# A change to a kernel

A Trainium2 kernel in raw Bass. Each change is traced through the code before it is run; then its result is given, and at the end why.

## The inputs

From the reference program:

~~~python
D_MODEL = 1024
BATCH = 1
SEQ = 256
DEPTH = 1
DEC_BATCH = 8
DEC_SEQ = 1
PAST_LEN = 2048
PAGE_SIZE = 128
D_CONV = D_MODEL // 2
CONV_GROUPS = 4
CONV_WIDTH = 3
D_REC = D_MODEL // 2
N_REC_HEADS = 4
HEAD_K = D_REC // N_REC_HEADS
HEAD_V = D_REC // N_REC_HEADS
D_MIX = D_CONV + D_REC
CHUNK = 64
N_META = 16
N_EXPERTS = 32
TOP_K = 4
D_FF = D_MODEL
SWIGLU_LIMIT = 7.0
SWIGLU_ALPHA = 1.702
EPS = 1e-5
SPLIT_SIZES = (D_CONV, D_CONV, D_CONV, D_REC, D_REC, D_REC, D_REC)
SPLIT_POINTS = tuple(int(p) for p in np.cumsum(SPLIT_SIZES)[:-1])
D_IN = sum(SPLIT_SIZES)
kernel_name = "hymba_conv_hgrn2_moe_step"
_drawn_inputs = setup_inputs
def setup_inputs(seed: int = 0) -> dict:
    key = jax.random.key(seed)
    ks = jax.random.split(key, 20)
    f32 = jnp.float32
    nrm = lambda k, shape, s: jax.random.normal(k, shape, f32) * s
    return {
        "x_prompt": nrm(ks[0], (BATCH, SEQ, D_MODEL), 1.0),
        "x_sample": nrm(ks[1], (DEC_BATCH, DEC_SEQ, D_MODEL), 1.0),
        "state_conv": nrm(ks[2], (DEPTH, DEC_BATCH, CONV_WIDTH - 1, D_CONV), 1.0),
        "state_rec": nrm(ks[3], (DEPTH, DEC_BATCH, N_REC_HEADS, HEAD_K, HEAD_V), 0.5),
        "meta_tokens": nrm(ks[4], (N_META, D_MODEL), 1.0),
        "norm_mix": 1.0 + nrm(ks[5], (DEPTH, D_MODEL), 0.02),
        "w_in": nrm(ks[6], (DEPTH, D_MODEL, D_IN), D_MODEL ** -0.5),
        "conv_w": nrm(ks[7], (DEPTH, CONV_WIDTH, D_CONV), CONV_WIDTH ** -0.5),
        "rec_lower_bound": nrm(ks[8], (DEPTH + 1, D_REC), 0.1),
        "rec_norm": 1.0 + nrm(ks[9], (DEPTH, D_REC), 0.02),
        "w_out": nrm(ks[10], (DEPTH, D_MIX, D_MODEL), D_MIX ** -0.5),
        "norm_ffn": 1.0 + nrm(ks[11], (DEPTH, D_MODEL), 0.02),
        "router_w": nrm(ks[12], (DEPTH, D_MODEL, N_EXPERTS), D_MODEL ** -0.5),
        "router_b": nrm(ks[13], (DEPTH, N_EXPERTS), 0.01),
        "expert_w1": nrm(ks[14], (DEPTH, N_EXPERTS, D_MODEL, 2 * D_FF), D_MODEL ** -0.5),
        "expert_b1": nrm(ks[15], (DEPTH, N_EXPERTS, 2 * D_FF), 0.01),
        "expert_w2": nrm(ks[16], (DEPTH, N_EXPERTS, D_FF, D_MODEL), D_FF ** -0.5),
        "expert_b2": nrm(ks[17], (DEPTH, N_EXPERTS, D_MODEL), 0.01),
        "norm_final": 1.0 + nrm(ks[18], (D_MODEL,), 0.02),
    }
def setup_inputs(seed=0):
    import zlib
    import numpy as np
    out = dict(_drawn_inputs(seed))
    spreads = {}
    factors = {'rec_norm': 2.934,
     'expert_b1': 8.0,
     'expert_b2': 8.0,
     'norm_final': 8.447,
     'router_b': 3.802}
    for name, (base, spread) in spreads.items():
        noise = np.random.default_rng([zlib.crc32(name.encode()), seed]).standard_normal(out[name].shape)
        drawn = base * np.exp(spread * noise) if base else spread * noise
        out[name] = __import__('jax').numpy.asarray(drawn.astype(out[name].dtype))
    for name, factor in factors.items():
        out[name] = (out[name] * factor).astype(out[name].dtype)
    return out
~~~

## The kernel

This version passes the check below. Parts that the changes do not touch are left out, as marked.

~~~python
import concourse.bass as bass
from concourse import mybir
from contextlib import ExitStack
F32 = mybir.dt.float32
BF16 = mybir.dt.bfloat16
U32 = mybir.dt.uint32
I32 = mybir.dt.int32
ALU = mybir.AluOpType
ACT = mybir.ActivationFunctionType
AX = mybir.AxisListType
P = 128
D = 1024
KT = D // P
HALF = D // 2
# ... lines 15 to 23 left out
CAP = 64
# ... lines 25 to 27 left out
PLACES = [0, 1, 2, 3, 8, 4, 9, 5, 6, 7, 10]
SLOTS = len(PLACES)
# ... lines 30 to 37 left out
BG, CG, HV, QG, FX, IV, OG = range(7)
# ... lines 39 to 44 left out
def build_step(nc, x_prompt, x_sample, state_conv, state_rec, meta_tokens, norm_mix, w_in, conv_w,
# ... lines 46 to 49 left out
    with ctx:
# ... lines 51 to 192 left out
        xgT3 = cut(xg, P)
# ... lines 194 to 201 left out
        ps = ctx.enter_context(nc.psum_tensor("ps", [P, 8, 512], F32))
# ... lines 203 to 217 left out
        ring_in = [sem(f"ring_in{t}") for t in range(SLOTS)]
        b1_in, b1_step, w_half = sem("b1_in"), sem("b1_step"), sem("w_half")
# ... lines 220 to 241 left out
        mix_ps, h_sb, h_sq, hrec_sb, hT_ps, hT_act, hT_dve, logitT_ps = [
            sem(n) for n in ("mix_ps", "h_sb", "h_sq", "hrec_sb", "hT_ps", "hT_act", "hT_dve",
# ... lines 244 to 253 left out
        a_ps, w_used, glu_sb, sig_sb, lin_sb, gl_sb, act_sb, actT_ps, actT_sb, y_sb = [
            sem(n) for n in ("a_ps", "w_used", "glu_sb", "sig_sb", "lin_sb", "gl_sb", "act_sb",
                             "actT_ps", "actT_sb", "y_sb")]
# ... lines 257 to 291 left out
        def wout_at(k, half, at=slice(0, 512)):
# ... lines 293 to 296 left out
        def run_passes(eng, first, later, again=None):
            asked = []
            def ask():
                eng.wait_ge(count_step, 2)
                asked.append(eng.value_load(maxcount_i[0:1, 0:1], min_val=0, max_val=NT))
            first(0, ask)
# ... lines 303 to 309 left out
        def first_pairs(eng, body, start, ask):
            for p in range(start, PAIRS):
                if p == PAIRS - 2:
                    ask()
                body(0, p, p == PAIRS - 1)
        def later_pairs(eng, c, body, start):
            with eng.Fori(start, PAIRS - 1) as p:
                body(c, p, False)
            body(c, PAIRS - 1, True)
        END = [(0, 0), (1, 0), (2, 0), (0, 1), (1, 1)]
        SUMS, RECIPS = len(END), 5
        def num(c, p):
# ... lines 322 to 328 stand in the diff
            return WIDE_AT <= g < WIDE_END and g % LOADS < 8
        def place_of(g):
            if g < WIDE_AT:
                return PLACES[g % SLOTS]
            p, j = g // LOADS, g % LOADS
            if is_wide(g):
                turn, side = 4 * (j // 8) + 2 * (j // 4) + j % 2, j // 2 % 2
            else:
                turn, side = j // 2, j % 2
            return DOUBLES[((p - WIDE_FROM) * (LOADS // 2) + turn) % len(DOUBLES)][side]
        def signal_of(g):
            return place_of(g - 2) if is_wide(g) and g % 4 >= 2 else place_of(g)
        totals = {place: 0 for place in range(SLOTS)}
        held_by = {}
        COUNT, FREED = {}, {}
        for g in range(PAIRS * LOADS):
            if not (is_wide(g) and g % 4 >= 2):
                totals[place_of(g)] += 16 * PIECES.get(g, 1)
            COUNT[g] = totals[signal_of(g)]
            FREED[g] = held_by.get(place_of(g), -1) + 1
            held_by[place_of(g)] = g
        FIRST_TOTAL = dict(totals)
        def landed(eng, c, p, j):
            if isinstance(c, int):
                g = p * LOADS + j
                eng.wait_ge(ring_in[signal_of(g)], COUNT[g])
                if g == SLOTS + 2:
                    eng.wait_ge(half_in[0], 16)
                return place_of(g)
# ... lines 358 to 360 left out
            eng.wait_ge(ring_in[place], (c * PAIRS + p - PAIRS) * (16 * uses) + (FIRST_TOTAL[place] + 16 * nth + 16))
            return place
        @block.sync
        def _(sp):
# ... lines 365 to 391 left out
            def load(g):
                p, j = g // LOADS, g % LOADS
                load_unit(place_of(g), j, 2 * p + j % 2)
# ... lines 395 to 397 left out
            def load_wide(g):
                p, j = g // LOADS, g % LOADS
                place = place_of(g)
                both = ring[:, place:place + 2, :].rearrange("p s n -> p (s n)")
                sp.dma_start(cut(both, 2 * D), w1_v[2 * p + j % 2, j // 4]).then_inc(ring_in[place], 16)
            def load_unit(place, j, e):
                if j < 8:
                    sp.dma_start(cut(ring[:, place, :], 2 * D), w1_rows(e, j)).then_inc(ring_in[place], 16)
                else:
                    sp.dma_start(cut(ring[:, place, :], D), w2_v[e, (j - 8) // 2]).then_inc(ring_in[place], 16)
            def load_half(g, half, signal):
                p, j = g // LOADS, g % LOADS
                e = 2 * p + j % 2
                to = ring[:, place_of(g), 2048 * half:2048 * half + 2048]
                if j < 8:
                    sp.dma_start(to, w1_rows(e, j)[:, half]).then_inc(signal, 16)
                else:
                    sp.dma_start(cut(to, D), w2_v[e, (j - 8) // 2, :, 2 * half:2 * half + 2]).then_inc(signal, 16)
            def load_quarter(g, half, quarter):
                p, j = g // LOADS, g % LOADS
                e = 2 * p + j % 2
                at = 2048 * half + 1024 * quarter
                to = ring[:, place_of(g), at:at + 1024]
                if j < 8:
                    part = w1_rows(e, j)[:, half, 1024 * quarter:1024 * quarter + 1024]
                else:
                    part = w2_v[e, (j - 8) // 2, :, 2 * half + quarter]
                sp.dma_start(to, part).then_inc(ring_in[place_of(g)], 16)
            sp.wait_ge(og_ps, 3)
            load(0)
# ... lines 428 to 431 left out
            load(1)
# ... lines 433 to 436 left out
            load_half(2, 0, ring_in[place_of(2)])
            load_half(SLOTS + 2, 1, half_in[0])
            sp.wait_ge(score_sb, len(SCORES))
            sp.wait_ge(nconv_step, 1)
            load(4)
            sp.wait_ge(os_ps, HEADS)
            sp.wait_ge(state_out, 16 * HEADS)
            load(5)
# ... lines 445 to 447 left out
            load(6)
            sp.wait_ge(cg_ps, 4)
            load(3)
            sp.wait_ge(yrec_sb, 3)
            load(8)
            sp.wait_ge(mixc_ps, 3)
            load(7)
            sp.wait_ge(mix_ps, 4)
            load_half(9, 0, ring_in[place_of(9)])
            sp.wait_ge(mix_ps, 6)
            load_half(9, 1, ring_in[place_of(9)])
            sp.dma_start(w_late, w1_rows(0, 2)[:, 1]).then_inc(ring_in[place_of(2)], 16)
            sp.wait_ge(conv_out, 32)
            sp.wait_ge(logitT_ps, 2)
            load(10)
            def load_first_pass():
                for half in range(2):
                    for quarter in range(2):
                        for e in range(2):
                            if (half, quarter) == (1, 1):
                                sp.wait_ge(w_used, e + 1)
                            else:
                                sp.wait_ge(w_half, 4 * half + 2 * quarter + e + 1)
                            load_quarter(SLOTS + e, half, quarter)
                for half in range(2):
                    for e in range(2):
                        g = SLOTS + 2 + e
                        if (e, half) == (0, 1):
                            continue
                        if half:
                            sp.wait_ge(w_used, g - SLOTS + 1)
# ... lines 479 to 486 stand in the diff
                    for j in (0, 1, 4, 5):
                        g = p * LOADS + j
                        sp.wait_ge(w_used, max(FREED[g], FREED[g + 2]))
                        load_wide(g)
                    for j in range(8, LOADS):
                        sp.wait_ge(w_used, FREED[p * LOADS + j])
                        load(p * LOADS + j)
                for g in range(WIDE_END, in_pieces):
                    sp.wait_ge(w_used, FREED[g])
                    load(g)
                for g0 in range(in_pieces, PAIRS * LOADS, 2):
                    for g in (g0, g0 + 1):
                        sp.wait_ge(w_used, FREED[g])
                        load_half(g, 0, ring_in[place_of(g)])
                    if g0 < PAIRS * LOADS - 2:
                        for g in (g0, g0 + 1):
                            load_half(g, 1, half_in[(g0 - in_pieces) // 2])
                for t, signal in ((2, half_in[2]), (3, step_in)):
                    for e in range(2):
                        sp.dma_start(ring[:, place_of(PAIRS * LOADS - 2 + e), t * D:(t + 1) * D],
                                     w2_v[E - 2 + e, 1, :, t]).then_inc(signal, 16)
            def load_later(c, p, last):
                for j in range(LOADS):
                    place = LATER_PLACES[j]
                    users = [m for m in range(LOADS) if LATER_PLACES[m] == place]
                    if j == users[0]:
                        sp.wait_ge(w_used, (c * PAIRS + p - 1) * LOADS + users[-1] + 1)
                    else:
                        sp.wait_ge(w_used, (c * PAIRS + p) * LOADS + users[0] + 1)
                    load_unit(place, j, p * 2 + j % 2)
            def load_end(c):
                sp.wait_ge(w_used, (c * PAIRS + PAIRS - 1) * LOADS + 2)
# ... lines 519 to 525 left out
            def store_first():
                for nth, (i, at) in ((1, (0, slice(0, HALF))), (3, (1, slice(HALF, D))), (4, (0, slice(HALF, D)))):
# ... lines 528 to 532 left out
            def store_rows(c):
                for n, (i, half) in enumerate(((0, 0), (0, 1), (1, 0), (1, 1))):
                    at = slice(half * HALF, (half + 1) * HALF)
# ... lines 536 to 539 left out
            def first_pass(c, ask):
                load_first_pass()
                ask()
# ... lines 543 to 556 left out
        def _(pool):
# ... lines 558 to 593 left out
            for u in range(4):
                steps = slice(2 * u, 2 * u + 2)
# ... lines 596 to 598 left out
            for part in range(3):
                pool.dma_start(b1_raw[32 * part:32 * part + 32, :], expert_b1[0]).then_inc(b1_in, 16)
# ... lines 601 to 640 left out
        def _(act):
# ... lines 642 to 660 left out
            act.activation(gmix, ps[:, 7, 0:8], ACT.Copy).then_inc(front_act, 1)
# ... lines 662 to 688 left out
            act.activation(b1_parts[0:96, :], b1_raw[0:96, :], ACT.Copy).then_inc(b1_step, 1)
            def copy_q(h):
# ... lines 691 to 693 left out
                act.activation(qS3[:, h, S0C:32], ps[:, Q_BANKS[h], S0C:32], ACT.Copy).then_inc(q_sb, 1)
# ... lines 695 to 700 left out
            def exps(n):
                c, l = STEPS[n]
                act.wait_ge(diff_sb, n + 1)
                for half in range(2):
                    part = ex3[:, n % 2].rearrange("p (m a i) -> p m a i", a=2, i=1 << l)[:, :, half]
                    last = act.activation(part, part, ACT.Exp, scale=(-1.0, 1.0)[half])
# ... lines 707 to 711 left out
            act.activation(b1_parts[64:96, :], b1_raw[64:96, :], ACT.Copy).then_inc(b1_step, 1)
            copy_q(3)
            for what, a in SCHEDULE:
                if what == "rows" and a[0] == IV and (a[2] or a[1] == 2):
                    i = a[1]
                    act.wait_ge(iv_ps, i + 1)
                    act.activation(vtok3[:, i, 0:WIDE[i]], ps[:, 5 + i, 0:WIDE[i]], ACT.Copy).then_inc(v_sb, 1)
# ... lines 719 to 725 left out
                if what == "proj" and a[0] == BG:
# ... lines 727 to 730 left out
                    act.activation(ctmp[:, S0C:TOK], ps[:, 5, S0C:TOK], ACT.Copy).then_inc(bg_sb, 1)
                if what == "b1":
                    act.activation(b1_parts[32:64, :], b1_raw[32:64, :], ACT.Copy).then_inc(b1_step, 1)
                if what == "vdiag":
                    act.wait_ge(front_sb, OWN_SB)
                    act.wait_ge(v_sb, 3)
                    for b in range(NS):
                        last = act.activation(vdiag[:, b * P:(b + 1) * P], vtok3[:, 2, 0:P], ACT.Copy, scale=own[:, b:b + 1])
                    last.then_inc(vdiag_sb, 1)
                if what == "s0":
                    act.wait_ge(s0_in, 16 * HEADS)
                    act.wait_ge(prep_sb, FS_DONE)
                    for b in range(NS):
                        last = act.activation(s0[:, a, b], s0[:, a, b], ACT.Copy, scale=fS3[:, a, b:b + 1])
                    last.then_inc(s0f_sb, 1)
                if what == "khat":
                    for c in range(2):
                        act.wait_ge(khatT_ps, c + 1)
                        act.activation(kk3[:, c], ps[:, c, :], ACT.Copy).then_inc(khatT_sb, 1)
                    act.wait_ge(khatT_ps, 3)
                    act.activation(kk3[:, 2, 0:P], ps[:, 4, 0:P], ACT.Copy)
                    act.activation(kk_meta[:, 0:P], ps[:, 4, 0:P], ACT.Copy, scale=meta_row).then_inc(khatT_sb, 1)
# ... lines 753 to 762 left out
            act.wait_ge(mix_ps, 1)
            for g in range(1, 4):
                act.activation(hs_parts[g - 1], ps[32 * g:32 * g + NS, 2, :], ACT.Copy).then_inc(hs_sb, 1)
# ... lines 766 to 770 left out
            act.wait_ge(h_sb, 1)
# ... lines 772 to 776 left out
            act.activation(in_unit(hnS[0:NS, :]), by_unit(h3[0:NS, 2]), ACT.Copy,
                           scale=hrstd[0:NS, 2:3]).then_inc(hi_sb, 1)
            act.wait_ge(hT_ps, 1)
            act.activation(held_s, ps[:, 3, 0:KT * NS], ACT.Copy)
            act.activation(hT3[:, :, 0:NS], ps[:, 3, 0:KT * NS].rearrange("p (t b) -> p t b", t=KT), ACT.Copy)\
                .then_inc(hT_act, 1)
            act.wait_ge(h_sb, 3)
# ... lines 784 to 787 left out
            act.activation(hT3[:, 0:4, NS:NS + P], ps[:, 0, :].rearrange("p (t b) -> p t b", t=4), ACT.Copy).then_inc(hT_act, 1)
            act.wait_ge(hrec_sb, 2)
            act.activation(in_unit(rows3[:, 0]), by_unit(h3[:, 0]), ACT.Copy, scale=hrstd[:, 0:1]).then_inc(rows_sb, 1)
            act.wait_ge(logitT_ps, 1)
            act.activation(logitT[:, 0:P + NS], ps[:, 2, 0:P + NS], ACT.Copy).then_inc(hT_act, 1)
            act.wait_ge(pool_parts, 2)
            act.activation(mid_s[0:NS, :], rest_s, ACT.Copy).then_inc(mid_sb, 1)
            act.wait_ge(h_sb, 4)
            act.activation(junk, h3[:, 1, 0:HALF], ACT.Square, accum_out=hssq_left).then_inc(h_sq, 1)
            act.wait_ge(hT_ps, 3)
            act.activation(hT3[:, 0:4, P + NS:NT], ps[:, 1, :].rearrange("p (t b) -> p t b", t=4), ACT.Copy)\
                .then_inc(hT_act, 1)
            act.wait_ge(h_sb, 6)
            act.wait_ge(h_sq, 3)
            act.activation(junk, h3[:, 1, HALF:D], ACT.Square, accum_out=hssq[:, 1:2]).then_inc(h_sq, 1)
            act.wait_ge(h_sq, 4)
            act.wait_ge(hrec_sb, 3)
            root_of(3, 1, hbias)
# ... lines 806 to 818 stand in the diff
                    at = slice(half * HALF, (half + 1) * HALF)
                    act.activation(sig[:, at], glu[:, at], ACT.Sigmoid, scale=ALPHA).then_inc(sig_sb, 1)
                def copy_act(half):
                    act.wait_ge(actT_ps, n * 2 + half + 1)
                    act.activation(actT3[:, 4 * half:4 * half + 4],
                                   ps[:, 6 + half, :].rearrange("p (t s) -> p t s", t=4), ACT.Copy)\
                        .then_inc(actT_sb, 1)
                act.wait_ge(ohgT_ps, n + 1)
                act.activation(ohgT[:, 0:NT], ps[:, 4, 0:NT], ACT.Copy).then_inc(ohgT_sb, 1)
                if last:
                    sigmoid(0)
                    copy_act(0)
# ... lines 831 to 836 stand in the diff
                    copy_xgT(n + 1, 0)
                    copy_act(0)
                    copy_xgT(n + 1, 1)
                    copy_act(1)
                for half in range(2):
                    at = slice(half * HALF, (half + 1) * HALF)
                    if half == 0:
                        act.wait_ge(b_ps, n + 1)
                    else:
                        act.wait_ge(w_used, n * LOADS + LOADS)
                    act.activation(ysb[:, at], psY[:, at], ACT.Copy).then_inc(y_sb, 1)
            def finish(c, first=False):
                def square(n):
                    i, half = END[n]
                    at = slice(half * HALF, (half + 1) * HALF)
# ... lines 852 to 867 left out
                if first:
                    act.wait_ge(fmul_sb, 1)
                    act.wait_ge(fbias_sb, 4)
                    act.activation(fin3[:, 1, 0:HALF], fin3[:, 1, 0:HALF], ACT.Copy,
                                   scale=frstd[:, 1:2]).then_inc(fleft_sb, 1)
                    act.wait_ge(fleft_sb, 1)
                    act.dma_start(y_prompt[0, P:2 * P, 0:HALF], fin3[:, 1, 0:HALF]).then_inc(out_done, 16)
# ... lines 875 to 878 left out
            def first_pass(c, ask):
                act.wait_ge(gffn_in, 16)
                act.wait_ge(xgT_ps, 1)
                for t in range(4):
                    moved = act.activation(xgT3[:, t], ps[:, 6, t * P:(t + 1) * P], ACT.Copy,
                                           scale=gffn_q[:, t:t + 1])
                    if t < 3:
                        moved.then_inc(xgT0_act, 1)
                moved.then_inc(xgT_sb, 2)
                act.wait_ge(gate_step, 1)
# ... lines 889 to 895 stand in the diff
                    copy_xgT(c * PAIRS, half)
                later_pairs(act, c, pair, 0)
                finish(c)
            run_passes(act, first_pass, later_pass)
        @block.vector
        def _(dve):
# ... lines 902 to 932 left out
            dve.tensor_tensor(xr3[:, :, 0:P0C], ps[:, 4, 0:KT * P0C].rearrange("p (t b) -> p t b", t=KT),
                              bcast(gmix.unsqueeze(2), [P, KT, P0C]), ALU.mult).then_inc(front_sb, 1)
# ... lines 935 to 992 left out
            def weigh(n):
                c, l = STEPS[n]
                split = lambda ap, half: ap.rearrange("p (m a i) -> p m a i", a=2, i=1 << l)[:, :, half]
# ... lines 996 to 1010 left out
            dve.tensor_tensor(router3, router3, bcast(gffn.unsqueeze(2), [P, KT, E]), ALU.mult).then_inc(prep_sb, 1)
# ... lines 1012 to 1014 left out
            for what, a in SCHEDULE:
# ... lines 1016 to 1081 left out
                if what == "outer":
                    dve.wait_ge(outer_ps, a + 1)
                    for bank, (h, n) in zip(OUTER_BANKS, ROUNDS[a]):
                        dve.wait_ge(s0f_sb, h + 1)
                        half = s0[:, h, 4 * n:4 * n + 4]
                        dve.tensor_tensor(half, half, ps[:, bank, :].rearrange("p (b v) -> p b v", v=P), ALU.add)\
# ... lines 1088 to 1141 left out
            def add_mix(i, half):
                at = slice(half * HALF, (half + 1) * HALF)
                dve.wait_ge(mix_ps, 2 + 2 * i + half)
                dve.tensor_tensor(h3[:, i, at], h3[:, i, at], ps[:, (6, 4)[i] + half, :], ALU.add).then_inc(h_sb, 1)
            def right_quarter(quarter):
                return slice(quarter * HALF // 2, (quarter + 1) * HALF // 2)
            def add_right(quarter):
                right = h3[:, 1, HALF:D][:, right_quarter(quarter)]
                dve.wait_ge(mix_ps, 5 + quarter)
                dve.tensor_tensor(right, right, ps[:, RIGHT_BANKS[quarter], 0:HALF // 2], ALU.add).then_inc(h_sb, 1)
            def turned_right(quarter):
                dve.wait_ge(hT_ps, 4 + quarter)
                dve.tensor_copy(hT3[:, 4 + 2 * quarter:6 + 2 * quarter, P + NS:NT],
                                ps[:, 3, right_quarter(quarter)].rearrange("p (t b) -> p t b", t=2)).then_inc(hT_dve, 1)
            def mark(ins):
                linked[0] += 1
                ins.then_inc(dve_link, 1)
            def scores_of(i, bank):
                r = [P, P, COPIES][i]
                return dve.scalar_tensor_tensor(logits3[0:r, i], ps[0:r, bank, 96 + i * E:96 + (i + 1) * E],
                                                hrstd[0:r, i:i + 1], rb[0:r], ALU.mult, ALU.add)
            def best_of(i):
                r = [P, P, COPIES][i]
# ... lines 1165 to 1176 left out
            def places(tiles, bank, nth):
                dve.wait_ge(pos_ps, nth)
                link(dve.tensor_tensor(posm3[:, tiles], cut(ps[:, bank, 192:192 + 3 * E], E)[:, tiles],
# ... lines 1180 to 1192 left out
            dve.wait_ge(mix_ps, 1)
            left, right = h3[0:NS, 2, 0:HALF], h3[0:NS, 2, HALF:D]
# ... lines 1195 to 1199 left out
            dve.tensor_tensor(right, right, hs_parts[2], ALU.add).then_inc(h_sb, 1)
# ... lines 1201 to 1205 left out
            dve.tensor_copy(hT3[:, 4:8, NS:NS + P], ps[:, 1, :].rearrange("p (t b) -> p t b", t=4)).then_inc(hT_dve, 1)
# ... lines 1207 to 1219 left out
            hot_tiles(slice(0, 1), 0).then_inc(oh0_sb, 1)
            hot_samples(0)
            choose(0).then_inc(oh_sb, 1)
            dve.wait_ge(pool_parts, 3)
            dve.tensor_copy(hnS[32:32 + NS, :], mid_s[0:NS, :])
# ... lines 1225 to 1234 stand in the diff
            dve.tensor_copy(logitT[:, P + NS:NT], ps[:, 2, P + NS:NT]).then_inc(hT_dve, 1)
            dve.wait_ge(logit_ps, 2)
            link(scores_of(1, 4))
            link(best_of(1))
            link(best_at(1))
# ... lines 1240 to 1262 left out
            def finish(c, first=False):
                def add(n):
# ... lines 1265 to 1269 left out
                    at = slice(half * HALF, (half + 1) * HALF)
# ... lines 1271 to 1275 left out
                def final(i, half):
                    at = slice(half * HALF, (half + 1) * HALF)
# ... lines 1278 to 1282 left out
                if first:
                    dve.wait_ge(end_added, 2)
                    dve.tensor_tensor(fin3[:, 1, 0:HALF], h3[:, 1, 0:HALF], gfin[:, 0:HALF], ALU.mult).then_inc(fmul_sb, 1)
# ... lines 1286 to 1293 left out
                if not first:
                    final(0, 1)
                recip(1)
                if not first:
# ... lines 1298 to 1301 left out
                if first:
                    final(1, 1)
                    final(0, 1)
            def pair(c, p, last, adds=True, first=False):
                n = num(c, p)
                if not first:
# ... lines 1308 to 1313 left out
                if not first:
                    dve.wait_ge(y_sb, n * 2)
                halves = [slice(half * HALF, (half + 1) * HALF) for half in range(2)]
                def clip(half):
# ... lines 1318 to 1320 left out
                    else:
                        dve.wait_ge(w_used, n * LOADS + 8)
# ... lines 1323 to 1331 left out
                    dve.wait_ge(gl_sb, n * 2 + half + 1)
                    dve.tensor_scalar(sig[:, at], psA[:, half * D + 1:(half + 1) * D:2], -LIMIT, LIMIT, ALU.max,
                                      ALU.min).then_inc(lin_sb, 1)
                def act(half):
                    at = halves[half]
# ... lines 1337 to 1343 stand in the diff
                        linear(half)
                        act(half)
                else:
                    clip(0)
                    clip(1)
                    gate(0)
# ... lines 1350 to 1354 left out
            def first_pass(c, ask):
                dve.wait_ge(gffn_in, 16)
                dve.wait_ge(xgT_ps, 2)
                for q in range(4):
                    dve.tensor_scalar(xgT3[:, 4 + q], ps[:, 7, q * P:(q + 1) * P], gffn_q[:, 4 + q:5 + q],
# ... lines 1360 to 1370 left out
                dve.wait_ge(w_used, 3)
# ... lines 1372 to 1383 left out
                pair(c, 0, False, adds=False, first=True)
                first_pairs(dve, pair, 1, ask)
                finish(c, first=True)
            def later_pass(c):
# ... lines 1388 to 1392 left out
                pair(c, 0, False, adds=False)
                later_pairs(dve, c, pair, 1)
# ... lines 1395 to 1397 left out
        def _(pe):
            mm = pe.matmul
# ... lines 1400 to 1406 left out
            for t in range(KT):
# ... lines 1408 to 1411 left out
            for t in range(KT):
# ... lines 1413 to 1415 left out
            for t in range(KT):
                turn_x(1, t).then_inc(front_ps, 1)
            for i, done in ((0, DIAG_0), (2, DIAG_2), (1, DIAG_1)):
                r, at = TILE_ROWS[i], TILE_COL[i]
                pe.wait_ge(front_sb, done)
                last = mm(ps[:, 5, at:at + r], ones[0:r, :], diag[0:r, at:at + r], start=True, stop=True)
            last.then_inc(front_ps, 1)
            def rows_of(g, i, half, bank, done):
                at = TILE_COL[i]
                for t in range(4 * half, 4 * half + 4):
                    last = mm(ps[:, bank, :], xT3[:, t, at:at + P], w_sb[g][:, t, :],
                              start=(t == 0), stop=(t == KT - 1))
                if half:
                    last.then_inc(done, 1)
            def stacked(g, bank, done):
                for t in range(KT):
                    for h in range(HEADS):
                        last = mm(ps[32 * h:32 * h + 32, bank, 0:P], xT3[:, t, 0:32],
                                  w_sb[g][:, t, h * P:(h + 1) * P], start=(t == 0), stop=(t == KT - 1))
                last.then_inc(done, 1)
            def columns_of(g, j, bank, done):
                pe.wait_ge(win_in[g], 16)
                for t in range(KT):
                    if g == QG and j == 0 and t % 2 == 0:
                        pe.wait_ge(xT_pool, t // 2 + 1)
                    last = mm(ps[:, bank, S0C:TOK], w_sb[g][:, t, j * P:(j + 1) * P], xT3[:, t, S0C:TOK],
                              start=(t == 0), stop=(t == KT - 1))
                last.then_inc(done, 1)
# ... lines 1444 to 1473 left out
            for what, a in SCHEDULE:
                if what == "rows":
# ... lines 1476 to 1482 left out
                    done = iv_ps if g == IV else og_ps
# ... lines 1484 to 1487 left out
                if what == "proj":
                    g, j = a
                    bank, done, used = {BG: (5, bg_ps, bg_sb), HV: (6, hv_ps, bx_sb), CG: (7, cg_ps, yconv_sb)}[g]
                    if j:
                        pe.wait_ge(used, j)
                    else:
                        pe.wait_ge(sog_sb, bank - 4)
# ... lines 1495 to 1585 left out
            def mix_right(quarter, steps):
                at = slice(quarter * HALF // 2, (quarter + 1) * HALF // 2)
                for k in steps:
                    last = mm(ps[:, RIGHT_BANKS[quarter], 0:HALF // 2], yT3[:, k, TILE_COL[1]:TILE_COL[1] + P],
                              wout_at(k, 1, at), start=(k == 0), stop=(k == KT - 1))
                return last
            def mix_samples(first):
                for t in range(4):
                    for n in range(2):
                        k = t if first else 4 + t
                        at = 64 * (t % 2) + 32 * n
                        last = mm(ps[at:at + NS, 2, :], yT3[:, k, S0C:S1C],
                                  wout_at(k, n), start=(k < 2), stop=(k >= KT - 2))
# ... lines 1599 to 1614 left out
            mix_samples(False).then_inc(mix_ps, 1)
            mix(0, False, [0]).then_inc(mix_ps, 1)
            def turn_rows(i, bank, columns, skip=0):
                r = [P, P, NS][i]
                out = ps[:, bank:bank + -(-len(columns) * r // 512), :].rearrange("p a n -> p (a n)")
                for t in columns:
                    at = skip + (t - columns[0]) * r
                    last = pe.transpose(out[:, at:at + r], h3[0:r, i, t * P:(t + 1) * P], ident[0:r, 0:r])
                last.then_inc(hT_ps, 1)
            def route(at, width, steps, done=None):
                for t in steps:
                    g = t % 4
                    last = mm(ps[32 * g:32 * g + 32, 2, at:at + width], router3[:, t], hT3[:, t, at:at + width],
                              start=(t < 4), stop=(t >= 4))
                if done is not None:
                    last.then_inc(done, 1)
            def logits(i):
                if i == 2:
                    for at in S_PART_AT:
                        last = mm(ps[at:at + 32, 3, 96 + i * E:96 + (i + 1) * E], logitT[:, 0:32], stack,
                                  start=True, stop=True)
                    return last
                return mm(ps[:, 3 + i, 96 + i * E:96 + (i + 1) * E], logitT[:, H_AT[i]:H_AT[i] + P], stack,
                          start=True, stop=True)
            POS_ORDER = [2, 0, 1]
            def positions(i):
                before = POS_ORDER[:POS_ORDER.index(i) + 1]
                if i == 2:
                    for at in S_PART_AT:
                        last = mm(ps[at:at + 32, 3, 192 + i * E:192 + (i + 1) * E], upto_b[0:NS, 0:32],
                                  member_b3[0:NS, 2], start=True, stop=True)
                    return last
                for m in before:
                    r = NS if m == 2 else P
                    last = mm(ps[:, 3 + 2 * i, 192 + i * E:192 + (i + 1) * E], (upto_b if m == i else ones_b)[0:r],
# ... lines 1650 to 1652 left out
            def rows_of_tile(m, t):
                return hnS[0:COPIES, part_cols(t)] if m == 2 else rows3[:, m, part_cols(t)]
            def hots(m):
                return (ohS3[0:COPIES] if m == 2 else oh4[:, m]).rearrange("p e s -> p (e s)")
            def gather_first(m, steps):
                for t in steps:
                    last = mm(ps[:, 6 + t // 4, (t % 4) * P:(t % 4 + 1) * P], rows_of_tile(m, t), hots(m),
# ... lines 1660 to 1662 left out
            def bias(banks=range(4)):
                for b in banks:
                    mm(ps[:, b, :], sel3.rearrange("p e s -> p (e s)"),
                       b1_parts[0:COPIES, b * 512:(b + 1) * 512], start=True, stop=False)
            pe.wait_ge(h_sb, 1)
            turn_rows(2, 3, range(KT))
            mix(0, False, [1]).then_inc(mix_ps, 1)
            pe.wait_ge(nconv_step, 3)
            mix(1, True, [0], range(1))
            pe.wait_ge(h_sb, 3)
            turn_rows(0, 0, range(KT))
# ... lines 1674 to 1676 left out
            pe.wait_ge(hT_dve, 1)
            route(0, P + NS, range(KT), logitT_ps)
            mix_right(0, range(2))
# ... lines 1680 to 1682 left out
            logits(2).then_inc(logit_ps, 1)
            mix_right(0, range(2, 4))
            mix_right(1, range(4)).then_inc(mixc_ps, 1)
            mix(1, False, [0], range(1))
            pe.wait_ge(member_sb, 2)
            positions(2)
# ... lines 1689 to 1705 stand in the diff
            route(P + NS, P, range(4, 6))
            pe.wait_ge(hT_dve, 3)
            route(P + NS, P, range(6, 8), logitT_ps)
            gather_first(0, range(2, 4))
            pe.wait_ge(hT_dve, 4)
            logits(1).then_inc(logit_ps, 1)
            gather_first(0, range(4, KT))
            pe.wait_ge(lo_sb, 1)
            pe.wait_ge(oh_sb, 1)
            gather_first(2, range(KT))
# ... lines 1716 to 1719 left out
            for n, m in enumerate(POS_ORDER):
                r = NS if m == 2 else P
                last = mm(ps[:, 4, 0:E], ones_b[0:r], member_b3[0:r, m], start=(n == 0), stop=(n == 2))
            last.then_inc(count_step, 1)
            bias(range(2, 4))
# ... lines 1725 to 1735 stand in the diff
            def rows(m, biases=False, held=False):
                if m == 2:
                    for g in range(4):
                        at = slice(g * D // 4, (g + 1) * D // 4)
                        last = mm(ps[32 * g:32 * g + 32, 4, 0:D // 4], ohgT[:, NP:GATED], ysb[:, at],
                                  start=True, stop=not biases and not held)
                    if held:
                        for t in range(KT):
                            g = t // 2
                            last = mm(ps[32 * g:32 * g + NS, 4, (t % 2) * P:(t % 2 + 1) * P],
                                      held_s[:, t * NS:(t + 1) * NS], ident, start=False, stop=(t % 2 == 1))
                    if biases:
                        for g in range(4):
                            at = slice(g * D // 4, (g + 1) * D // 4)
                            last = mm(ps[32 * g:32 * g + NS, 4, 0:D // 4], combT[:, NP:NT], b2_sb[:, at],
# ... lines 1751 to 1753 left out
                for half in range(2):
                    at = slice(half * HALF, (half + 1) * HALF)
                    last = mm(ps[:, 4 + 2 * m + half, :], ohgT[:, m * P:(m + 1) * P], ysb[:, at], start=True, stop=not biases)
                    if biases:
                        last = mm(ps[:, 4 + 2 * m + half, :], combT[:, m * P:(m + 1) * P], b2_sb[:, at], start=False, stop=True)
                last.then_inc(rows_ps, 1)
            def end_rows(c):
                for n, (m, half) in enumerate(END):
                    if n == 0:
                        pe.wait_ge(y_sb, (c + 1) * (2 * PAIRS) - 1)
                    if n == 2:
                        pe.wait_ge(y_sb, (c + 1) * (2 * PAIRS))
                        for g in range(4):
                            last = mm(ps[32 * g:32 * g + 32, 6, 0:D // 4], ohgT[:, NP:GATED],
                                      ysb[:, g * D // 4:(g + 1) * D // 4], start=True, stop=True)
                    else:
                        last = mm(ps[:, 2 * m + half, :], ohgT[:, m * P:(m + 1) * P],
                                  ysb[:, half * HALF:(half + 1) * HALF], start=True, stop=True)
                    last.then_inc(end_ps, 1)
                pe.wait_ge(fsq_sb, c * SUMS + 3)
                for g in range(4):
                    last = mm(ps[32 * g:32 * g + 32, 7, 0:2], stack, fssq[:, 2, :], start=True, stop=True)
                last.then_inc(fsum_ps, 1)
            def turn_comb():
                pe.wait_ge(comb_sb, 1)
                for i in range(3):
                    r = [P, P, NS][i]
                    last = mm(ps[COPIES:P, 5, i * P:i * P + r], comb3[0:r, i], ident[0:r, 0:r], start=True, stop=True)
# ... lines 1782 to 1784 left out
            def pair(c, p, last, adds=True, first=False):
                n = num(c, p)
                before = rows_before(c, p)
                split = last and isinstance(c, int)
# ... lines 1789 to 1791 left out
                elif not first:
                    pe.wait_ge(end_added, c * SUMS)
                if not first:
                    bias()
                    pe.wait_ge(xgT_sb, n * 2 + 2)
                def turn_gates():
                    pe.wait_ge(ohg_sb, n + 1)
                    for m in range(3):
                        r = [P, P, NS][m]
                        gated = ohgS3[0:NS] if m == 2 else oh4[:, m]
                        done = pe.transpose(ps[:, 4, m * P:m * P + r], gated.rearrange("p e s -> p (e s)"),
# ... lines 1803 to 1809 stand in the diff
                        slot = [landed(pe, c, p, t + e) for e in range(2)]
                    if first and t < 3:
                        pe.wait_ge(xgT0_act, t + 1)
                    if first and t == 3:
                        pe.wait_ge(xgT_sb, 2)
                    if first and t > 3:
                        pe.wait_ge(xgT0_dve, t - 3)
                    if split and t == 7 and banks[0] == 0:
# ... lines 1818 to 1822 left out
                    for b in banks:
                        for e in range(2):
                            col = (t % 2) * 2 * D + b * HALF
                            done = mm(ps[CAP * e:CAP * e + CAP, b, :], xgT3[:, t, CAP * e:CAP * e + CAP],
                                      w_late[:, col - 2 * D:col - 2 * D + HALF] if first and (t, e) == (3, 0) else
                                          ring[:, slot[e], col:col + HALF], start=False, stop=(t == KT - 1))
                            if t % 2 and b == 3:
                                done.then_inc(w_used, 1)
                            if first and (t, b) in ((0, 1), (0, 3), (1, 1), (2, 3)):
                                done.then_inc(w_half, 1)
                        if t == KT - 1 and b == 1:
                            done.then_inc(a_ps, 1)
                    if first and t == 5:
                        turn_comb()
                    if adds and t in (1, 2, 4):
                        m = (1, 2, 4).index(t)
                        if m == 0:
                            pe.wait_ge(y_sb, n * 2)
                        if biases and m == 0:
                            pe.wait_ge(b2_in, 16)
                            pe.wait_ge(combT_sb, 1)
                        if m == 2:
# ... lines 1845 to 1851 stand in the diff
                    for q in range(4):
                        done = pe.transpose(ps[:, 6 + half, q * P:(q + 1) * P],
# ... lines 1854 to 1877 stand in the diff
                            for e in range(2):
                                col = t * D + half * HALF
                                done = mm(ps[CAP * e:CAP * e + CAP, 4 + half, :],
                                          actT3[:, 4 * v + t, CAP * e:CAP * e + CAP],
                                          ring[:, slot[e], col:col + HALF], start=(v == 0 and t == 0),
# ... lines 1883 to 1888 stand in the diff
                pair(c, 0, False, adds=False, first=True)
                first_pairs(pe, pair, 1, ask)
                end_rows(c)
            def later_pass(c):
                gather(c * PAIRS)
                pair(c, 0, False, adds=False)
                later_pairs(pe, c, pair, 1)
# ... lines 1896 to 1900 left out
OUTPUT_SHAPES = [(1, NP, D), (NS, 1, D), (1, 1, 2, HALF), (1, 1, HEADS, P, P), (1, NS, 2, HALF),
# ... lines 1902 to 1917 left out
~~~

## The check

Each version is built for the chip and then run in the instruction-level simulator with its race detector on. The run must end, and the outputs must be finite and agree with the reference within bounds. A version can fail by a data race, a semaphore race, a deadlock, NaN or inf, wrong values, a read of memory that it has not written, or a refusal by the build. The simulator fills memory that was never written with NaN and refuses most reads of bytes that still belong to an earlier tile.

## Change 1, to the kernel above

~~~diff
--- before.py
+++ after.py
@@ -322,7 +322,8 @@
             return c * PAIRS + p
         def rows_before(c, p):
             return c * (3 * PAIRS - 3) + (p - 1) * 3
-        PIECES = {2: 2, 9: 2, SLOTS: 4, SLOTS + 1: 4, SLOTS + 3: 2}
+        FIRST_GATHER = 6
+        PIECES = {2: 2, 9: 2, SLOTS: 4, SLOTS + 1: 4, SLOTS + 3: 2, SLOTS + 8: 2, SLOTS + 9: 2}
         WIDE_AT = WIDE_FROM * LOADS
         WIDE_END = WIDE_TO * LOADS
         def is_wide(g):
@@ -479,8 +480,19 @@
                         else:
                             sp.wait_ge(w_half, 6 + e + 1)
                         load_half(g, half, ring_in[place_of(g)])
+                for g in range(SLOTS + 4, SLOTS + 8):
+                    sp.wait_ge(w_used, g - SLOTS + 1)
+                    load(g)
+                for half in range(2):
+                    for e in range(2):
+                        g = SLOTS + 8 + e
+                        if half:
+                            sp.wait_ge(w_used, g - SLOTS + 1)
+                        else:
+                            sp.wait_ge(w_half, 8 + e + 1)
+                        load_half(g, half, ring_in[place_of(g)])
                 in_pieces = PAIRS * LOADS - 6
-                for g in range(SLOTS + 4, WIDE_AT):
+                for g in range(SLOTS + 10, WIDE_AT):
                     sp.wait_ge(w_used, FREED[g])
                     load(g)
                 for p in range(WIDE_FROM, WIDE_TO):
@@ -806,13 +818,13 @@
             act.wait_ge(hrec_sb, 4)
             act.wait_ge(lo_sb, 1)
             act.activation(in_unit(rows3[:, 1]), by_unit(h3[:, 1]), ACT.Copy, scale=hrstd[:, 1:2]).then_inc(rows_sb, 1)
-            def copy_xgT(n, half):
+            def copy_xgT(n, half, bank=4):
                 act.wait_ge(xgT_ps, n * 2 + half + 1)
                 for q in range(4):
-                    last = act.activation(xgT3[:, 4 * half + q], ps[:, 4 + half, q * P:(q + 1) * P], ACT.Copy,
+                    last = act.activation(xgT3[:, 4 * half + q], ps[:, bank + half, q * P:(q + 1) * P], ACT.Copy,
                                           scale=gffn_q[:, 4 * half + q:4 * half + q + 1])
                 last.then_inc(xgT_sb, 1)
-            def pair(c, p, last):
+            def pair(c, p, last, first=False):
                 n = num(c, p)
                 def sigmoid(half):
                     act.wait_ge(glu_sb, n * 2 + half + 1)
@@ -831,6 +843,13 @@
                     sigmoid(1)
                     copy_act(1)
                     act.activation(small[:, 110:111], small[:, 111:112], ACT.Sqrt)
+                elif first:
+                    sigmoid(0)
+                    copy_act(0)
+                    sigmoid(1)
+                    copy_act(1)
+                    copy_xgT(1, 0, FIRST_GATHER)
+                    copy_xgT(1, 1, FIRST_GATHER)
                 else:
                     sigmoid(0)
                     sigmoid(1)
@@ -889,7 +908,8 @@
                 act.activation(gate4, gate4, ACT.Exp).then_inc(gate_step, 1)
                 act.wait_ge(combT_ps, 1)
                 act.activation(combT, ps[COPIES:P, 5, 0:NT], ACT.Copy).then_inc(combT_sb, 1)
-                first_pairs(act, pair, 0, ask)
+                pair(c, 0, False, first=True)
+                first_pairs(act, pair, 1, ask)
                 finish(c, first=True)
             def later_pass(c):
                 for half in range(2):
@@ -1225,10 +1245,10 @@
             dve.tensor_copy(hnS[64:64 + NS, :], rest_s).then_inc(lo_sb, 1)
             add_mix(1, 0)
             add_right(0)
+            add_right(1)
             dve.wait_ge(h_sq, 3)
             dve.tensor_scalar(hbias, hssq_left, 1.0 / D, EPS, ALU.mult, ALU.add).then_inc(hrec_sb, 1)
             turned_right(0)
-            add_right(1)
             turned_right(1)
             recip(3, 1)
             dve.wait_ge(logitT_ps, 2)
@@ -1337,7 +1357,7 @@
                     dve.wait_ge(lin_sb, n * 2 + half + 1)
                     dve.scalar_tensor_tensor(glu[:, at], sig[:, at], 1.0, glu[:, at], ALU.add, ALU.mult)\
                         .then_inc(act_sb, 1)
-                if last:
+                if last or first:
                     for half in range(2):
                         clip(half)
                         gate(half)
@@ -1689,17 +1709,16 @@
             positions(0).then_inc(pos_ps, 1)
             mix(1, False, [0], range(1, 4)).then_inc(mix_ps, 1)
             mix_right(0, range(4, KT)).then_inc(mix_ps, 1)
+            mix_right(1, range(4, KT)).then_inc(mix_ps, 1)
             pe.wait_ge(h_sb, 4)
             turn_rows(1, 1, range(4))
-            mix_right(1, range(4, 6))
             pe.wait_ge(oh0_sb, 1)
             pe.wait_ge(h_sb, 5)
             turn_rows(1, 3, range(4, 6))
-            mix_right(1, range(6, KT)).then_inc(mix_ps, 1)
+            pe.wait_ge(h_sb, 6)
+            turn_rows(1, 3, range(6, 8), HALF // 2)
             pe.wait_ge(rows_sb, 1)
             gather_first(0, range(2))
-            pe.wait_ge(h_sb, 6)
-            turn_rows(1, 3, range(6, 8), HALF // 2)
             pe.wait_ge(hT_act, 4)
             route(P + NS, P, range(4))
             pe.wait_ge(hT_dve, 2)
@@ -1725,11 +1744,11 @@
             pe.wait_ge(rows_sb, 2)
             pe.wait_ge(oh0_sb, 2)
             gather_first(1, range(KT))
-            def gather(n):
+            def gather(n, bank=4):
                 pe.wait_ge(oh_sb, n + 1)
                 for t in range(KT):
                     for m in range(3):
-                        last = mm(ps[:, 4 + t // 4, (t % 4) * P:(t % 4 + 1) * P], rows_of_tile(m, t), hots(m),
+                        last = mm(ps[:, bank + t // 4, (t % 4) * P:(t % 4 + 1) * P], rows_of_tile(m, t), hots(m),
                                   start=(m == 0), stop=(m == 2))
                     if t % 4 == 3:
                         last.then_inc(xgT_ps, 1)
@@ -1803,7 +1822,7 @@
                                             ident[0:r, 0:r])
                     done.then_inc(ohgT_ps, 1)
                 order = [(t, range(4)) for t in range(KT)]
-                if last:
+                if last or first:
                     order[6:] = [(6, (0, 1)), (7, (0, 1)), (6, (2, 3)), (7, (2, 3))]
                 for t, banks in order:
                     if t % 2 == 0 and banks[0] == 0:
@@ -1845,7 +1864,7 @@
                             pe.wait_ge(added, before + 1)
                         rows(m, biases, isinstance(c, int) and isinstance(p, int) and p == 1)
                 pe.wait_ge(ohgT_sb, n + 1)
-                if not last:
+                if not last and not first:
                     gather(n + 1)
                 def turn_act(half):
                     pe.wait_ge(act_sb, n * 2 + half + 1)
@@ -1854,24 +1873,28 @@
                                             glu[:, half * HALF + q:(half + 1) * HALF:4], ident)
                     done.then_inc(actT_ps, 1)
                 turn_act(0)
-                if not last:
+                if not last and not first:
                     turn_act(1)
                 for v in range(2):
                     if last and v and not split:
                         turn_act(1)
+                    if first and v:
+                        pe.wait_ge(actT_sb, 2)
+                        gather(1, FIRST_GATHER)
                     pe.wait_ge(actT_sb, n * 2 + v + 1)
                     slot = [landed(pe, c, p, 8 + 2 * v + e) for e in range(2)]
-                    for part in range(2 if split else 1):
+                    parts = 2 if split or (first and not v) else 1
+                    for part in range(parts):
                         if part and not v:
                             turn_act(1)
-                        if part:
+                        if part and split:
                             pe.wait_ge(half_in[1 + v], 32)
-                        steps = range(2 * part, 2 * part + 2) if split else range(4)
+                        steps = range(2 * part, 2 * part + 2) if parts == 2 else range(4)
                         order = [(half, t) for half in range(2) for t in steps]
                         if v and part:
                             order = [(half, t) for t in steps for half in range(2)]
                         for half, t in order:
-                            if not last and v == 0 and t == 0:
+                            if not last and not first and v == 0 and t == 0:
                                 pe.wait_ge(xgT_sb, n * 2 + 3 + half)
                             if split and v and (half, t) == (0, 3):
                                 pe.wait_ge(step_in, 32)
@@ -1883,6 +1906,8 @@
                                           stop=(v == 1 and t == 3))
                                 if half and t == 3:
                                     done.then_inc(w_used, 1)
+                                if first and not v and half and t == 1:
+                                    done.then_inc(w_half, 1)
                             if v and (half, t) == (0, 3):
                                 done.then_inc(b_ps, 1)
             def first_pass(c, ask):
~~~

### Trace

1. The diff, in order.
 - `PIECES` gains `SLOTS + 8: 2, SLOTS + 9: 2`; `FIRST_GATHER = 6`.
 - SP: g=15..18 loaded whole, g=19 and 20 in halves gated on `w_half` and `w_used`.
 - ACT: `copy_xgT` takes a bank; pair 0 gets its own order.
 - DVE: `add_right(1)` moves before `turned_right(0)`; `if last or first`.
 - PE, mixing: `mix_right(1, ...)` becomes one piece; the `turn_rows(1, 3, range(6, 8), HALF // 2)` moves up.
 - PE, pair 0: order of t=6,7 split by banks, `gather(1)` moved into v=1 on banks 6 and 7, v=0 of w2 in two parts with new `w_half` increments.

2. Ring bookkeeping. SLOTS = 11, and the loads per pair are eight w1 and four w2, so g=19 is (p=1, j=7) and g=20 is (p=1, j=8). Their places are those of g=8 and g=9. With 2 pieces, `totals` grows by 32, and each `load_half` adds 16, so `COUNT` is met only by both halves. For place_of(20), g=9 already had 2 pieces, so its count goes 32 to 64. `FIRST_TOTAL` follows the same table. This closes.

3. `w_half`. Does 9 mean that the first half of g=8 is free? The w1 loop gives (0,1),(0,3),(1,1),(2,3) times two e, which is 8. The new increment is at v=0, half=1, t=1, giving 9 for e=0 and 10 for e=1. Before it, e=0 has read t=0,1 of both halves, columns 0..2047. Matmuls complete in program order (the Trainium skill, TensorE page). SP waits `8 + e + 1` for half 0 and `g - SLOTS + 1` = 9, 10 for half 1. Those w_used values come at half=1, t=3. The bytes are free in each case.

4. Can SP and PE block each other? Pair 0's v=0 needs g=8 and 9, loaded in the prelude; v=1 needs g=10 (prelude) and g=11 (quarters, on SP's queue behind the waits on w_half up to 6 and w_used 1). Loads 15..18 wait for w_used 5..8, given in the w1 loop. In the new order the t=7, b=3 step still gives w_used 7 and 8, after every read of those slots. No cycle.

5. The pair 0 chain between ACT, DVE and PE. DVE: clip(0), gate(0), linear(0), act(0), then half 1. ACT: sigmoid(0), copy_act(0), sigmoid(1), copy_act(1), copy_xgT(1,0), copy_xgT(1,1). PE: turn_act(0) after act_sb 1, then part 0, then `if part and not v: turn_act(1)` after act_sb 2. That needs sig_sb 2, which ACT gives after copy_act(0), which needs only actT_ps 1. Then PE waits actT_sb 2 and gathers; ACT's copy_xgT wait 3 and 4 on xgT_ps are met by that gather. It runs through. clip(0) reads banks 0 and 1 after a_ps at t=7, b=1, while PE writes banks 2 and 3; clip(1) waits w_used 8.

6. Banks 6 and 7 in pair 0. gather(1) overwrites the transposed activations after `pe.wait_ge(actT_sb, 2)`, so both ACT copies are over. Pair 1's `rows(1)` writes banks 6 and 7 after `pe.wait_ge(xgT_sb, n * 2 + 2)` = 4, reached by the first 2 plus two copies. xgT3 is overwritten only after xgT_ps 3, behind all of pair 0's w1 matmuls. Banks 4 and 5 for w2 are free: ohgT_sb 1 follows the combT copy on ACT's FIFO. `start` at t=0 and continuation at t=2,3 keep each group in its own bank, untouched by the transposes into bank 7.

7. `oh_sb` 2 for the later gather: the producer for n=1 is in lines left out. The gather only moves later, and the xgT_ps counts keep their numbers, so a consumer counting them still waits for the right gather.

8. Mixing on PE. mix_ps 4, 5, 6 now come in a row from mix(1,...), mix_right(0) and mix_right(1); `add_right(quarter)` waits 5 + quarter, so values 5 and 6 match. `add_mix(1, 0)` gives h_sb 4, add_right(0) gives 5, add_right(1) gives 6. None of these waits for a transpose, so there is no cycle with PE's h_sb waits.

9. Bank 3. PE now does:
 `pe.wait_ge(h_sb, 5)`, `turn_rows(1, 3, range(4, 6))` giving hT_ps 4, `pe.wait_ge(h_sb, 6)`, `turn_rows(1, 3, range(6, 8), HALF // 2)` giving hT_ps 5.
 The counts are: tile 2 gives 1, tile 0 gives 2, (1, 1) gives 3, then 4 and 5. The first of the pair writes bank 3 columns 0..255, the second columns 256..511, on all 128 partitions. DVE's `turned_right(0)` waits hT_ps 4 and reads `ps[:, 3, 0:256]`.
 Question: what keeps the second transpose out of bank 3 while DVE reads it?

10. In the earlier version h_sb 6 came from add_right(1), which stood behind turned_right(0) on DVE's queue. So PE's wait for 6 also ordered the second transpose behind the read. Now DVE runs add_right(1), waits h_sq 3, writes hbias, and only then does turned_right(0). h_sb 6 can be given before the read starts, and PE's remaining waits between the two transposes are only that one.

11. Any other path from the read back to PE? The read gives hT_dve 2, which PE awaits only after gather_first(0, range(2)) and route range(4), behind the second transpose. `oh0_sb` 1 and `rows_sb` 1 precede or do not involve the read. In the other direction, the read waits only for hT_ps 4, not 5, and h_sq 3 comes from ACT's square of the left half, with no dependence on hT_ps 5. So the PE write and the DVE read of bank 3 are unordered both ways.

12. The columns are disjoint, so no bytes are corrupted by overlap. The Trainium skill, PSUM page, states however that two engines in one bank and quadrant at once raise `PSUM_COLLISION` whether or not the columns are disjoint, and that guarding must be by bank × quadrant. Both touch all four quadrants.

13. The remaining places: route on bank 2 still waits hT_act 4, behind ACT's read of bank 2. turned_right(1) after hT_ps 5 has no PE writer behind it in bank 3 in the printed lines. Where turn_gates is called lies in lines left out; the split order of t=6,7 was already used by `last`.

14. Weighing: ring halves, semaphore totals and the pair 0 order hold. The one fault is the reordered `add_right(1)`, which removed the implied order between DVE's bank 3 read and PE's next transpose there. It is a PSUM bank conflict that a race detector can see. The doubt is whether the h_sq wait delays DVE so that accesses do not overlap in time under a detector that looks only at time. The forecast is a data race at bank 3.

Verdict before the run: it fails with a data race (chance of passing: 12 in 100).

### Result

The version failed with a data race.

~~~text
PsumBankConflict: PSUM bank conflict (core 0): DVE READ(ps) and the earlier PE WRITE(ps) both use PSUM bank 3, partitions 0-31, and nothing orders them: the earlier instruction is PE instruction #516 and engine DVE is only synchronized with PE instructions through #514.
Prior Instruction I-3603 :  PE Matmult out=[dt.float32@ps_set+1920:[[4096, 128], [1, 128]]] in=[dt.float32@mem_set:[[11160, 128], [1, 128]], dt.float32@mem_set+2176:[[11160, 128], [1, 128]]] start_tensor_calc=True stop_tensor_calc=True is_transpose=True tile_size=(128, 128) tile_position=(0, 0)  update:S[hT_ps]++1
Current Instruction I-2056 : DVE TensorCopy wait:S[hT_ps]>=4 out=[dt.float32@ring_set+42152:[[45056, 128], [264, 2], [1, 128]]] in=[dt.float32@ps_set+1536:[[4096, 128], [1, 256]]]  update:S[hT_dve]++1
~~~

## Trying a fix

Steps 9 to 12 found it. PE #516, at `ps_set+1920`, ends the transposes giving `hT_ps` 5; DVE's `TensorCopy` at 1536 waits only for `hT_ps` 4, #514. PE needs `hT_dve` 2, the read's completion, before its next bank 3 write; this keeps the new order.

~~~diff
--- before.py
+++ after.py
@@ -1717,4 +1717,5 @@
             turn_rows(1, 3, range(4, 6))
             pe.wait_ge(h_sb, 6)
+            pe.wait_ge(hT_dve, 2)
             turn_rows(1, 3, range(6, 8), HALF // 2)
             pe.wait_ge(rows_sb, 1)
~~~

The read gives `hT_dve` 2, so the second pair of transposes now starts after it. The new wait closes no cycle: the read needs `hT_ps` 4, `mix_ps` 6 and `h_sq` 3, and PE gives its part before the wait. No count changes. The remaining risk is a second fault in pair 0, likely only where left-out lines meet the new order, such as the place of `turn_gates`; the printed ring and bank orders hold. Chance of passing: 86 in 100.

The patched version passed the check.

The pass confirms that the missing order was the fault's cause and that the new wait closes no cycle; the patched version was not run on a chip. The patch cures the fault and keeps every hunk. It gives up any overlap of the second pair of transposes with `turned_right(0)`, and puts that pair behind `h_sq` 3 too. Placing wait and pair after `gather_first(0, range(2))` would also serve. The later `pe.wait_ge(hT_dve, 2)` is now redundant.

## Why change 1 failed

The deciding rule is the PSUM bank rule in the Trainium skill: two engines must be kept apart by bank × quadrant, even on disjoint columns. Before the change, `add_right(1)` stood behind `turned_right(0)` on DVE's queue, so PE's wait for `h_sb` 6 kept the second pair back.

A chip would be harmed whenever the two overlap in time: a collision raises an error, and colliding reads mostly return wrong data.

The trace in hindsight. The forecast before the first run was right: steps 9 to 11 found the very pair and the lost order. Step 13 is false where it says `turned_right(1)` "has no PE writer behind it in bank 3 in the printed lines": `bias(range(2, 4))` writes banks 2 and 3. It is ordered, though, by the earlier `pe.wait_ge(hT_dve, 3)`, the count that `turned_right(1)` gives. Step 12's words that "no bytes are corrupted by overlap" hold only in that neither access covers the other's bytes: a colliding read mostly returns wrong data on disjoint columns too. Step 14's doubt about a detector that looks only at time is settled: the message objects because "nothing orders them". Step 7 rested on left-out lines for `oh_sb`, and step 13 on them for the call of `turn_gates`. The pass of the patched version bears out steps 2 to 6, since it keeps those edits.

To carry over. When an instruction that signals is moved ahead of a PSUM access on the same queue, check whether another engine's wait on that signal was also what kept its next access out of the same bank and quadrant; disjoint columns there do not help.
